# A change to a kernel

A Trainium2 kernel in Tile for eight cores. Each change is traced through the code before it is run; then its result is given, and at the end why.

## The inputs

From the reference program:

~~~python
D_MODEL = 1024
BATCH = 1
SEQ = 256
DEPTH = 2
N_A = DEPTH // 2
N_B = DEPTH - N_A
N_DENSE = (DEPTH + 1) // 2
N_MOE = DEPTH // 2
LA_HEADS = 8
LA_DK = 128
LA_DV = 128
QK_W = LA_HEADS * LA_DK
V_W = LA_HEADS * LA_DV
QKV_W = 2 * QK_W + V_W
A_PROJ_W = QKV_W + V_W + 2 * LA_HEADS
CONV_W = 4
CHUNK = 64
SW_HEADS = 16
SW_KV_HEADS = 4
SW_GROUP = SW_HEADS // SW_KV_HEADS
SW_HD = 64
Q_W = SW_HEADS * SW_HD
KV_W = SW_KV_HEADS * SW_HD
WINDOW = 128
BLOCK = 128
N_BUCKETS = 32
MAX_DIST = 128
D_FF = 3584
N_EXPERTS = 8
TOP_K = 2
EPS = 1e-6
NEG_INF = -1e30
kernel_name = "yoco_gdn_swa_sink_moe"
_drawn_inputs = setup_float32
def setup_float32(seed: int = 0) -> dict:
    key = jax.random.key(0)
    ks = iter(jax.random.split(key, 32))
    D = D_MODEL
    def nrm(shape, scale):
        return jax.random.normal(next(ks), shape, jnp.float32) * scale
    def gain(shape):
        return 1.0 + nrm(shape, 0.02)
    x = nrm((BATCH, SEQ, D), 1.0)
    a_norm = gain((N_A, D))
    a_w_in = nrm((N_A, D, A_PROJ_W), D ** -0.5)
    a_conv = nrm((N_A, CONV_W, QKV_W), CONV_W ** -0.5)
    a_log_decay = jnp.log(jax.random.uniform(next(ks), (N_A, LA_HEADS), jnp.float32, 1.0, 16.0))
    dt = jnp.exp(jax.random.uniform(next(ks), (N_A, LA_HEADS), jnp.float32,
                                    math.log(1e-3), math.log(1e-1)))
    a_dt_bias = dt + jnp.log(-jnp.expm1(-dt))
    a_out_norm = gain((N_A, LA_DV))
    a_w_out = nrm((N_A, V_W, D), V_W ** -0.5)
    kv_norm = gain((D,))
    kv_w = nrm((D, 2 * KV_W), D ** -0.5)
    k_norm = gain((SW_HD,))
    b_norm = gain((N_B, D))
    b_w_q = nrm((N_B, D, Q_W), D ** -0.5)
    q_norm = gain((N_B, SW_HD))
    b_sinks = nrm((N_B, SW_HEADS), 1.0)
    b_w_o = nrm((N_B, Q_W, D), Q_W ** -0.5)
    rel_bias = nrm((N_BUCKETS, SW_HEADS), 0.5)
    ffn_norm = gain((DEPTH, D))
    dense_w_gate = nrm((N_DENSE, D, D_FF), D ** -0.5)
    dense_w_up = nrm((N_DENSE, D, D_FF), D ** -0.5)
    dense_w_down = nrm((N_DENSE, D_FF, D), D_FF ** -0.5)
    moe_router = nrm((N_MOE, D, N_EXPERTS), D ** -0.5)
    moe_w_gate = nrm((N_MOE, N_EXPERTS, D, D_FF), D ** -0.5)
    moe_w_up = nrm((N_MOE, N_EXPERTS, D, D_FF), D ** -0.5)
    moe_w_down = nrm((N_MOE, N_EXPERTS, D_FF, D), D_FF ** -0.5)
    return {"x": x, "a_norm": a_norm, "a_w_in": a_w_in, "a_conv": a_conv,
            "a_log_decay": a_log_decay, "a_dt_bias": a_dt_bias, "a_out_norm": a_out_norm,
            "a_w_out": a_w_out, "kv_norm": kv_norm, "kv_w": kv_w, "k_norm": k_norm,
            "b_norm": b_norm, "b_w_q": b_w_q, "q_norm": q_norm, "b_sinks": b_sinks,
            "b_w_o": b_w_o, "rel_bias": rel_bias, "ffn_norm": ffn_norm,
            "dense_w_gate": dense_w_gate, "dense_w_up": dense_w_up, "dense_w_down": dense_w_down,
            "moe_router": moe_router, "moe_w_gate": moe_w_gate, "moe_w_up": moe_w_up,
            "moe_w_down": moe_w_down}
def setup_float32(seed=0):
    import zlib
    import numpy as np
    out = dict(_drawn_inputs(seed))
    spreads = {}
    factors = {'k_norm': 4.7, 'b_norm': 5.383, 'q_norm': 8.0, 'b_sinks': 22.081}
    for name, (base, spread) in spreads.items():
        noise = np.random.default_rng([zlib.crc32(name.encode()), seed]).standard_normal(out[name].shape)
        drawn = base * np.exp(spread * noise) if base else spread * noise
        out[name] = __import__('jax').numpy.asarray(drawn.astype(out[name].dtype))
    for name, factor in factors.items():
        out[name] = (out[name] * factor).astype(out[name].dtype)
    return out
def setup_inputs():
    return {k: jnp.asarray(v).astype(jnp.bfloat16) for k, v in setup_float32(0).items()}
~~~

## The kernel

This version passes the check below. Parts that the changes do not touch are left out, as marked.

~~~python
import ml_dtypes
import numpy as np
import concourse.bass as bass
from concourse import mybir
BF = mybir.dt.bfloat16
F16 = mybir.dt.float16
F32 = mybir.dt.float32
I32 = mybir.dt.int32
A = mybir.ActivationFunctionType
OP = mybir.AluOpType
AX = mybir.AxisListType
P = 128
G8 = [list(range(8))]
EPS = 1e-6
def input_shard_spec():
    a = ("core_a", "core_b", "hbm")
    return {
        "moe_w_gate": (None, a, None, None),
        "moe_w_up": (None, a, None, None),
        "moe_w_down": (None, a, None, None),
        "dense_w_gate": (None, None, a),
        "dense_w_up": (None, None, a),
# ... lines 23 to 27 left out
def _t5_bucket(dist):
    n = np.maximum(dist, 0)
    safe = np.maximum(n, 1).astype(np.float32)
    large = 16 + (np.log(safe / 16) / np.log(128 / 16) * 16).astype(np.int32)
    large = np.minimum(large, 31)
    return np.where(n < 16, n, large).astype(np.int32)
def _consts():
    i = np.arange(P)
    ident = np.eye(P)
# ... lines 37 to 43 left out
    blk = (i[:, None] // 64 == i[None, :] // 64).astype(np.float64)
# ... lines 45 to 56 left out
def kernel(tc, ins, outs):
# ... lines 58 to 67 left out
    with es:
        es.enter_context(tc.manual_schedule())
        cp = es.enter_context(tc.sbuf_pool(name="const", bufs=1))
        gp = es.enter_context(tc.sbuf_pool(name="gu", bufs=11))
        pp = es.enter_context(tc.psum_pool(name="ps", bufs=8))
        dr = es.enter_context(tc.tile_pool(name="dr", bufs=1, space=bass.MemoryType.DRAM))
        def ps(name, shape=(P, 512), dt=F32):
            return pp.tile(list(shape), dt, tag="ps", name=name)
        def gate_on(dma, on):
            tc.add_manual_dep(
                dma.ins, on.ins.name,
                mybir.DependencyInfo(mybir.DependencyClass.Sync, mybir.DependencyReason.DATA),
                reason="window")
        nc.scalar.preload_act_table_set("natural_log_exp_and_others")
        wA = es.enter_context(tc.sbuf_pool(name="watt", bufs=1))
        pools = []
        def phase(name, side="right"):
            p = tc.sbuf_pool(name=name, bufs=1, reuse_waits="tile", side=side)
            pools.append(p)
            return p.__enter__()
        def end_phase():
            pools.pop().__exit__(None, None, None)
        wD = phase("dense")
        sp = phase("gdn", "left")
        x = sp.tile([P, 2, 1024], BF, name="x", tag="x")
        c16 = cp.tile([P, c16_np.shape[1]], F16, name="c16")
        c32 = cp.tile([P, c32_np.shape[1]], F32, name="c32")
        rowsA = sp.tile([8, P], BF, name="rowsA")
        rowsB = sp.tile([16, P], BF, name="rowsB")
        rowsC = sp.tile([34, P], BF, name="rowsC")
        bc = sp.tile([P, 4], BF, name="bc")
        rb = sp.tile([32, 2], BF, name="rb")
        win = ins["a_w_in"][0]
        wba = sp.tile([P, 8, 2], BF, name="wba")
        wqkv = sp.tile([P, 8, 3, P], BF, name="wqkv")
        wz = sp.tile([P, 8, P], BF, name="wz")
        nc.gpsimd.memset(rowsB[:], 0.0)
        def cols_of(off, n):
            return win[:, bass.ds(pid * (P if n > 1 else 1) + off, n)].rearrange("(k p) f -> p k f", p=P)
# ... lines 107 to 130 left out
        xo = sp.tile([32, 1024], BF, name="xo")
        nc.sync.dma_start(out=xo[:], in_=ins["x"][0][bass.ds(pid * 32, 32), :])
        wout = sp.tile([P, 1024], BF, name="wout")
        nc.sync.dma_start(out=wout[:], in_=ins["a_w_out"][0])
        oh = sp.tile([32, 383], F16, name="oh")
        nc.sync.dma_start(out=oh[:], in_=oh_d[:, :])
        neg = sp.tile([P, 383], BF, name="neg")
        nc.sync.dma_start(out=neg[:], in_=neg_d[0:1, :].partition_broadcast(P))
        dgu = wD.tile([P, 8, 2, 448], BF, name="dgu")
        nc.sync.dma_start(out=dgu[:, :, 0, :], in_=ins["dense_w_gate"][0].rearrange("(k p) f -> p k f", p=P))
        nc.sync.dma_start(out=dgu[:, :, 1, :], in_=ins["dense_w_up"][0].rearrange("(k p) f -> p k f", p=P))
        ddn = wD.tile([P, 4, 1024], BF, name="ddn")
        nc.sync.dma_start(out=ddn[:, 0:3, :], in_=ins["dense_w_down"][0][0:384, :].rearrange("(k p) f -> p k f", p=P))
        nc.sync.dma_start(out=ddn[0:64, 3, :], in_=ins["dense_w_down"][0][384:448, :])
        wmix = wD.tile([P, 8, P], BF, name="wmix")
        wq = sp.tile([P, 8, P], BF, name="wq")
        nc.sync.dma_start(out=wq[:], in_=ins["b_w_q"][0].rearrange("(k p) f -> p k f", p=P))
        wkk = sp.tile([P, 8, 64], BF, name="wkk")
        wv = sp.tile([P, 8, 64], BF, name="wv")
# ... lines 150 to 153 left out
        wo = wA.tile([P, 1024], BF, name="wo", tag="wo")
        nc.sync.dma_start(out=wo[:], in_=ins["b_w_o"][0])
        wr = wA.tile([P, 8, 8], BF, name="wr")
# ... lines 157 to 159 left out
        def load_gu(i, on=None, js=(0, 1)):
            if js[0] == 0:
                gu.append(gp.tile([P, 2, 8, 256], BF, tag="gu", name=f"gu{i}"))
            for j in js:
                d = nc.sync.dma_start(
                    out=gu[i][:, j],
                    in_=ins[("moe_w_gate", "moe_w_up")[j]][0, 0][:, i * 256:(i + 1) * 256].rearrange("(k p) f -> p k f", p=P))
                if on is not None:
                    gate_on(d, on)
        dn_pieces = [(h, f0, f1) for h in range(2) for q in range(4) for f0, f1 in ((7 * q, 7 * q + 4), (7 * q + 4, 7 * q + 7))]
        def load_dn(on, n):
            for _ in range(n):
                h, f0, f1 = dn_pieces.pop(0)
                d = nc.sync.dma_start(
                    out=dn[h][:, f0:f1, :],
                    in_=ins["moe_w_down"][0, 0][f0 * P:f1 * P, h * 512:(h + 1) * 512].rearrange("(k p) f -> p k f", p=P))
                if on is not None:
                    gate_on(d, on)
# ... lines 178 to 180 left out
        ident = c16[:, 0:128]
        def levT(l):
            return c16[:, 128 * (1 + l):128 * (2 + l)]
# ... lines 184 to 189 left out
        onesb = cp.tile([P, P], BF, name="onesb")
        nc.vector.memset(onesb[:], 1.0)
        onesw = cp.tile([P, 512], BF, name="onesw")
        nc.vector.memset(onesw[:], 1.0)
        ones16 = cp.tile([P, P], F16, name="ones16")
        nc.vector.memset(ones16[:], 1.0)
        epsc = cp.tile([P, 1], F32, name="epsc")
        nc.vector.memset(epsc[:], EPS)
        onec = cp.tile([P, 1], F32, name="onec")
        nc.vector.memset(onec[:], 1.0)
        lnsc = cp.tile([P, 1], F32, name="lnsc")
        nc.vector.memset(lnsc[:], float(np.log(P ** -0.5)))
        identb = cp.tile([P, P], BF, name="identb")
        nc.vector.tensor_copy(identb[:], ident)
        def bcast(ap, shape):
            return ap.to_broadcast(shape)
        cols = cp.tile([P, 64], F32, name="cols")
        def gain_cols(rt, n, parts):
            prow = ps("prow", (P, 64), BF)
            nc.tensor.transpose(prow[:, 0:n], rt[:], identb[0:n, 0:n])
            for d, s0, m in parts:
                nc.vector.tensor_copy(cols[:, d:d + m], prow[:, s0:s0 + m])
        def warm(n, at=3, on=None):
            for i in range(n):
                pw = ps("pwarm")
                mm = nc.tensor.matmul(pw[:], onesb[:], onesw[:], start=True, stop=True)
                if i == at and on is not None:
                    on(mm)
        ss = sp.tile([P, 2], F32, name="ss")
        rs = sp.tile([P, 2], F32, name="rs")
        xs = sp.tile([P, 2, 1024], F16, name="xs", tag="xs")
        xnT = sp.tile([P, 8, 256], F16, name="xnT")
        warm(6)
        gain_cols(rowsA, 8, [(0, 0, 8)])
        for T in range(2):
# ... lines 225 to 233 left out
        for T in range(2):
# ... lines 235 to 251 left out
        for T in range(2):
# ... lines 253 to 255 left out
        qkvp = sp.tile([P, 3, 260], F16, name="qkvp")
        nc.gpsimd.memset(qkvp[:, :, 0:4], 0.0)
        dcw = sp.tile([P, 3, 4, P], F16, name="dcw")
        for t in range(4):
            nc.vector.tensor_scalar(dcw[:, 1, t, :], ident, cols[:, 44 + t:45 + t], None, op0=OP.mult)
        scal = cp.tile([P, 8], F32, name="scal")
        nc.vector.tensor_copy(scal[:, 0:4], bc[:])
        nc.scalar.activation(scal[:, 4:5], scal[:, 0:1], A.Exp)
        ba = sp.tile([P, 2, 2], F32, name="ba")
        nc.vector.tensor_copy(ba[:], pba[:].rearrange("p (t f) -> p f t", t=2))
        u = sp.tile([P, 2], F32, name="u")
        nc.vector.tensor_scalar(u[:], ba[:, 1, :], scal[:, 1:2], None, op0=OP.add)
        ua = sp.tile([P, 2], F32, name="ua")
# ... lines 269 to 271 left out
        beta = sp.tile([P, 2], F32, name="beta")
# ... lines 273 to 277 left out
        g = sp.tile([P, 2], F32, name="g")
        nc.vector.tensor_scalar(g[:], u[:], scal[:, 4:5], -1.0, op0=OP.mult, op1=OP.mult)
        gB = sp.tile([P, 2, P], F32, name="gB")
        bB = sp.tile([P, 2, P], F32, name="bB")
# ... lines 282 to 287 left out
        def proj(j):
            pjs[j] = ps("pj", (P, 256))
            for k in range(8):
                nc.tensor.matmul(pjs[j][:], wqkv[:, k, j, :], xnT[:, k, :], start=(k == 0), stop=(k == 7))
        pcs, esl = {}, {}
        def conv_in(j):
            nc.scalar.copy(qkvp[:, j, 4:260], pjs[j][:])
        def conv_mm(j):
            pcs[j] = ps("pc", (P, 256))
            for t in range(4):
                nc.tensor.matmul(pcs[j][:], dcw[:, j, t, :], qkvp[:, j, 1 + t:257 + t], start=(t == 0), stop=(t == 3))
        def sil_max(j):
            esl[j] = sp.tile([P, 256], F32, name=f"esil{j}")
            nc.vector.tensor_scalar(esl[j][:], pcs[j][:], -40.0, None, op0=OP.max)
        def sil_act(j, i):
            e = esl[j]
            if i == 1:
                nc.scalar.activation(e[:], e[:], A.Ln, bias=onec[:])
            else:
                nc.scalar.activation(e[:], e[:], A.Exp, scale=-1.0)
        def sil_mul(j, out):
            nc.vector.tensor_tensor(out, pcs[j][:], esl[j][:], op=OP.mult)
        def mkdcw(j):
            for t in range(4):
                nc.vector.tensor_scalar(dcw[:, j, t, :], ident, cols[:, 40 + 4 * j + t:41 + 4 * j + t], None, op0=OP.mult)
        qkvs = sp.tile([P, 2, 256], F32, name="qkvs")
        v16 = sp.tile([P, 256], F16, name="v16")
        sqb = sp.tile([P, 2, 256], BF, name="sqb")
        rqk = sp.tile([P, 2, 256], F32, name="rqk")
        qkn = sp.tile([P, 2, 256], F16, name="qkn")
# ... lines 318 to 320 left out
        def l2_sq(j):
            nc.vector.tensor_tensor(sqb[:, j, :], qkvs[:, j, :], qkvs[:, j, :], op=OP.mult)
        def l2_mm(j):
            pssd[j] = ps("pss", (P, 256))
            nc.tensor.matmul(pssd[j][:], onesb[:], sqb[:, j, :], start=True, stop=True)
        def l2_act(j, i):
            if i == 0:
                nc.scalar.activation(rqk[:, j, :], pssd[j][:], A.Ln, bias=epsc[:])
            else:
                nc.scalar.activation(rqk[:, j, :], rqk[:, j, :], A.Exp, scale=-0.5)
        def l2_mul(j):
            nc.vector.tensor_tensor(qkn[:, j, :], qkvs[:, j, :], rqk[:, j, :], op=OP.mult)
# ... lines 333 to 350 left out
        Gc = sp.tile([P, 3], F32, name="Gc")
        nc.vector.tensor_copy(Gc[:, 0:2], pGc[:])
        nc.vector.tensor_scalar(Gc[:, 2:3], Gc[:, 0:1], pG[:, 127:128], None, op0=OP.subtract)
        D = sp.tile([P, 3, P], F32, name="D")
# ... lines 355 to 364 left out
        zt = sp.tile([P, 2, P], F32, name="zt")
        pzz = ps("pzz", (P, 256))
        nc.scalar.copy(qkvp[:, 2, 4:260], pjs[2][:])
        for T in range(2):
# ... lines 369 to 371 left out
        DD = sp.tile([P, 2, 3, P], F32, name="DD", tag="xs")
        DB, DI = DD[:, 0], DD[:, 1]
# ... lines 374 to 377 left out
        AT = sp.tile([P, 3, P], F16, name="AT")
        BT = sp.tile([P, 2, 7, P], F16, name="BT", tag="x")
# ... lines 380 to 388 left out
        XX = {}
        def put(c, i, src, eng):
            t = sp.tile([P, P], F16, name=f"xx{c}{i}", bufs=2)
            if eng == "a":
                nc.scalar.copy(t[:], src)
            else:
                nc.vector.tensor_copy(t[:], src)
            XX[c, i] = t
        for c in range(2):
            py = ps("py", (P, 128))
            nc.tensor.matmul(py[:], ident, ident, start=True, stop=False)
            nc.tensor.matmul(py[:], BT[:, c, 0, :], ident, start=False, stop=True)
            z = sp.tile([P, P], F16, name=f"xx{c}1", bufs=2)
# ... lines 402 to 405 left out
        def level(l, fa, fb):
            W = {}
            for c in range(2):
                py = ps("py", (P, 128))
                nc.tensor.matmul(py[:], ident, ident, start=True, stop=False)
                nc.tensor.matmul(py[:], BT[:, c, l, :], XX[c, 0][:], start=False, stop=True)
                W[c] = sp.tile([P, P], F16, name=f"w{c}", bufs=2)
# ... lines 413 to 430 left out
        def mkbt(c):
            nc.vector.tensor_tensor(BT[:, c, 2:7, :], bcast(AT[:, c, :].unsqueeze(1), [P, 5, P]), levs[:, 2:7], op=OP.mult)
        keep = {}
        def v_tr():
            keep["ptk"] = ps("ptk", (P, 256), F16)
            for c in range(2):
                nc.tensor.transpose(keep["ptk"][:, c * 128:(c + 1) * 128], v16[:, c * 128:(c + 1) * 128], ident)
        vb = sp.tile([P, 2, P], F16, name="vb")
        def v_b(c):
            nc.scalar.activation(vb[:, c, :], keep["ptk"][:, c * 128:c * 128 + 128], A.Copy, scale=beta[:, c:c + 1])
        def at2():
            nc.vector.tensor_tensor(DB[:, 2, :], D[:, 2, :], pB[:, 128:256], op=OP.mult)
            nc.vector.tensor_tensor(AT[:, 2, :], pK[:, 256:384], DB[:, 2, :], op=OP.mult)
        def q_mm():
            keep["pQ"] = ps("pQ", (P, 384))
            for i, (a_, b_) in enumerate(((0, 0), (1, 1), (0, 1))):
                nc.tensor.matmul(keep["pQ"][:, i * 128:(i + 1) * 128], kT[:, a_ * 128:(a_ + 1) * 128],
                                 qT[:, b_ * 128:(b_ + 1) * 128], start=True, stop=True)
        aT = sp.tile([P, 3, P], F16, name="aT")
        def q_ev():
            nc.vector.tensor_tensor(aT[:], keep["pQ"][:].rearrange("p (a b) -> p a b", a=3), DI, op=OP.mult)
        ez = sp.tile([P, 256], F32, name="ez")
        def z_max():
            nc.vector.tensor_scalar(ez[:], pzz[:], -40.0, None, op0=OP.max)
        def z_act(i):
            if i == 1:
                nc.scalar.activation(ez[:], ez[:], A.Ln, bias=onec[:])
            else:
                nc.scalar.activation(ez[:], ez[:], A.Exp, scale=-1.0)
        F = lambda f, *a_: (lambda: f(*a_))
# ... lines 461 to 466 left out
        wqf = wA.tile([P, 8, P], F16, name="wqf", tag="wqf")
        nc.gpsimd.tensor_tensor(wqf[:], wq[:], bcast(cols[:, 32:40].unsqueeze(2), [P, 8, P]), op=OP.mult)
        wkf = wA.tile([P, 8, P], F16, name="wkf", tag="wkf")
        for h in range(2):
            nc.gpsimd.tensor_tensor(wkf[:, :, h * 64:h * 64 + 64], wkk[:], bcast(cols[:, 24:32].unsqueeze(2), [P, 8, 64]), op=OP.mult)
        wvf = wA.tile([P, 8, 64], F16, name="wvf", tag="wvf")
        nc.gpsimd.tensor_tensor(wvf[:], wv[:], bcast(cols[:, 24:32].unsqueeze(2), [P, 8, 64]), op=OP.mult)
        gq = cp.tile([P, 1], F32, name="gq")
        nc.vector.tensor_scalar(gq[:], cols[:, 53:54], 0.125, None, op0=OP.mult)
        wr32 = cp.tile([P, 8, 8], F32, name="wr32")
# ... lines 477 to 482 left out
        vn = sp.tile([P, 2, P], F16, name="vn")
# ... lines 484 to 488 left out
        so = sp.tile([P, 2], F32, name="so")
        osq = sp.tile([P, P], F32, name="osq")
        oz = sp.tile([P, 2, P], F16, name="oz")
        oT = sp.tile([P, 256], F16, name="oT")
        r1 = sp.tile([P, P], F16, name="r1")
# ... lines 494 to 501 left out
        def o_out(po, c):
            nc.vector.scalar_tensor_tensor(oz[:, c, :], po[:], so[:, c:c + 1], zt[:, c, :], op0=OP.mult, op1=OP.mult)
            pot = ps("pot", (P, 128), F16)
            nc.tensor.transpose(pot[:], oz[:, c, :], ident)
            if c == 0:
                nc.scalar.activation(oT[:, 0:128], pot[:], A.Copy, scale=cols[:, 52:53])
            else:
                nc.vector.tensor_scalar(oT[:, 128:256], pot[:], cols[:, 52:53], None, op0=OP.mult)
# ... lines 510 to 519 left out
        hT = cp.tile([P, 8, 32], F32, name="hT")
        TB = cp.tile([P, 2, 256], BF, name="TB")
        fbs = []
        def prep_mid():
            pxo = ps("pxo", (P, 256), BF)
            for k in range(8):
                nc.tensor.transpose(pxo[:, k * 32:(k + 1) * 32], xo[:, k * 128:(k + 1) * 128], identb[0:32, 0:32])
            nc.vector.tensor_copy(hT[:], pxo[:].rearrange("p (k t) -> p k t", k=8))
            rbB = sp.tile([32, 2, P], F16, name="rbB")
            nc.vector.tensor_copy(rbB[:], bcast(rb[:].unsqueeze(2), [32, 2, P]))
            for h in range(2):
                pb = ps("pb", (P, 383))
                nc.tensor.matmul(pb[:], rbB[:, h, :], oh[:], start=True, stop=True)
                fb = sp.tile([P, 383], BF, name="fb", bufs=2)
                fb_op = nc.vector.tensor_tensor(fb[:], pb[:], neg[:], op=OP.add)
                fbs.append(fb)
            load_gu(2, fb_op, (1,))
        def bias_bounce():
            dbs = [dr.tile([P, 383], BF, name=f"db{h}") for h in range(2)]
            for h in range(2):
                nc.sync.dma_start(out=dbs[h][:], in_=fbs[h][:])
            for h in range(2):
                fl = dbs[h][:].flatten()
                nc.sync.dma_start(out=TB[:, h, :], in_=fl[127:127 + 128 * 382].rearrange("(p s) -> p s", s=382)[:, 0:256])
        def pieces_of(nm, n, cols_, tag, dt=F16):
            return [cp.tile([P, 8, cols_(i)], dt, tag=f"{tag}{i}", name=f"{tag}{i}_{nm}") for i in range(n)]
        HV = ((0, 4), (4, 8))
        def exchange_sum(parts, nm, mid=None, after=None, add=None, cuts=HV, tail=None):
            n = len(cuts)
            src = [cp.tile([P, 8, b - a, 32], F16, tag=f"xsrc{i}", name=f"xsrc{i}") for i, (a, b) in enumerate(cuts)]
            dst = [cp.tile([P, 8, (b - a) * 32], F16, tag=f"xdst{i}", name=f"xdst{i}_" + nm) for i, (a, b) in enumerate(cuts)]
            extra, ext_fn = tail if tail is not None else ([], None)
            def sum_piece(i):
                a, b = cuts[i]
                pe = ps("pe", (P, (b - a) * 32))
                for r in range(8):
                    mm = nc.tensor.matmul(pe[:], ident, dst[i][:, r, :], start=(r == 0), stop=(r == 7))
                    if r == 0 and i == 0 and after is not None:
                        after(mm)
                pev = pe[:].rearrange("p (k t) -> p k t", t=32)
                if add is not None:
                    add(a, b, pev)
                else:
                    nc.vector.tensor_tensor(hT[:, a:b, :], hT[:, a:b, :], pev, op=OP.add)
                    nc.vector.tensor_tensor(sqo[:, a:b, :], hT[:, a:b, :], hT[:, a:b, :], op=OP.mult)
            sqo = cp.tile([P, 8, 32], BF, name="sqo")
            with tc.collective(replica_groups=G8, shared_outs=[d[:] for d in dst] + extra, sems=n + len(extra)) as cc:
                for i, (a, b) in enumerate(cuts):
                    for k in range(a, b):
                        p = parts(k)
                        pv = p.rearrange("p (s t) -> p s t", s=8)
                        if k % 2 == 0:
                            nc.vector.tensor_copy(src[i][:, :, k - a, :], pv)
                        else:
                            nc.scalar.copy(src[i][:, :, k - a, :], pv)
                    inc = cc.remote_dma_broadcast_einops(
                        dst[i][:], src[i][:].rearrange("p s k t -> p s (k t)"), remote_sem=cc.sems[i],
                        rearrange="R p S f -> S p R f")
                    cc.wait_inc(cc.sems[i], inc, acquire=[dst[i][:]])
                if mid is not None:
                    mid()
                if ext_fn is not None:
                    for i in range(n):
                        sum_piece(i)
                        ext_fn(cc, i, cc.sems[n + i])
            if ext_fn is None:
                for i in range(n):
                    sum_piece(i)
            return sqo
        def rstd_own(sq):
            pq = ps("pq", (P, 32))
            for k in range(8):
                nc.tensor.matmul(pq[:], onesb[:], sq[:, k, :], start=(k == 0), stop=(k == 7))
            r = cp.tile([P, 32], F32, name="rso")
            nc.scalar.activation(r[:], pq[:], A.Ln, bias=epsc[:], scale=1.0 / 1024)
            nc.scalar.activation(r[:], r[:], A.Exp, scale=-0.5)
            return r
        def norm_gather(base, r, nm, nwarm, on):
            hl = [cp.tile([P, 4, 32], F16, tag=f"hl{i}", name=f"hl{i}_{nm}") for i in range(2)]
            al = [cp.tile([P, 8, 4, 32], F16, tag=f"hnA{i}", name=f"hnA{i}_{nm}") for i in range(2)]
            with tc.collective(replica_groups=G8, shared_outs=[t[:].rearrange("p r k t -> p r (k t)") for t in al], sems=2) as cc:
                for i in range(2):
                    mm = nc.vector.tensor_tensor(hl[i][:], base[:, 4 * i:4 * i + 4, :], bcast(r[:].unsqueeze(1), [P, 4, 32]), op=OP.mult)
                    d = al[i][:].rearrange("p r k t -> p r (k t)")
                    inc = cc.remote_dma_broadcast_einops(d, hl[i][:].rearrange("p k t -> p (k t)"), remote_sem=cc.sems[i],
                                                         repeat="R p f -> S p R f")
                    cc.wait_inc(cc.sems[i], inc, acquire=[d])
            on(mm)
            warm(nwarm)
            return lambda k: al[k // 4][:, :, k % 4, :]
        def silu_mul(out, pg, pu, nm):
            nc.scalar.activation(out, pg, A.Silu)
            return nc.vector.tensor_tensor(out, out, pu, op=OP.mult)
        def parts1(k):
            p = ps("pw", (P, 256))
            nc.tensor.matmul(p[:], wout[:, k * 128:(k + 1) * 128], oT[:], start=True, stop=True)
            return p[:]
        sq = exchange_sum(parts1, "a", lambda: (prep_mid(), warm(2)), lambda m: load_gu(3, m, (0,)))
        bias_bounce()
# ... lines 619 to 621 left out
        dn = [dp.tile([P, 28, 512], BF, name=f"dn{h}") for h in range(2)]
        sp = phase("ffn")
        r = rstd_own(sq)
        hg = cp.tile([P, 8, 32], F32, name="hg")
        nc.gpsimd.tensor_tensor(hg[:], hT[:], bcast(cols[:, 8:16].unsqueeze(2), [P, 8, 32]), op=OP.mult)
        hnA = norm_gather(hg, r, "f", 9, lambda m: (load_gu(3, m, (1,)), load_gu(4, m)))
        actT = sp.tile([P, 4, 256], F16, name="actT")
        pgus = [None] * 4
        def up_mm(f, k0, k1):
            if k0 == 0:
                pgus[f] = [ps("pgu", (P, 256)) for j in range(2 if f < 3 else 1)]
            for j in range(2 if f < 3 else 1):
                for k in range(k0, k1):
                    w = dgu[:, k, j, f * 128:(f + 1) * 128] if f < 3 else wmix[:, k, :]
                    mm = nc.tensor.matmul(pgus[f][j][:], w, hnA(k), start=(k == 0), stop=(k == 7))
                    if f == 0 and j == 0 and k == 0:
                        for i in range(5, 7):
                            load_gu(i, mm)
                        load_gu(7, mm, (0,))
        up_mm(0, 0, 4)
        up_mm(1, 0, 4)
        for f in range(4):
# ... lines 644 to 648 left out
            sg = sp.tile([P, 256], F32, name="sg", bufs=2)
# ... lines 650 to 656 left out
        def dmm(k, f):
            K = P if f < 3 else 64
            nc.tensor.matmul(pds[k][:], ddn[0:K, f, k * 128:(k + 1) * 128], actT[0:K, f, :], start=(f == 0), stop=(f == 3))
        def parts2(k):
            if k == 0:
                for kk in range(2):
                    pds[kk] = ps("pd", (P, 256))
                    for f in range(3):
                        dmm(kk, f)
            elif k > 1:
                pds[k] = ps("pd", (P, 256))
                for f in range(3):
                    dmm(k, f)
            dmm(k, 3)
            return pds[k][:]
        sq = exchange_sum(parts2, "b", lambda: (nc.scalar.preload_act_table_set("natural_log_exp_and_others"), warm(6, 4, lambda m: load_gu(7, m, (1,)))), lambda m: load_dn(m, 1))
        end_phase()
        end_phase()
        sp = phase("att")
        r = rstd_own(sq)
        hrA = norm_gather(hT, r, "r", 9, lambda m: load_gu(8, m))
        blkb = cp.tile([P, P], BF, name="blkb")
        nc.vector.tensor_copy(blkb[:], blk16)
        qk = sp.tile([P, 2, 256], F16, name="qk")
        sq2 = sp.tile([P, 2, 256], BF, name="sq2")
        rn = sp.tile([P, 2, 256], F32, name="rn")
        pqk = {1: ps("pqk", (P, 256)), 0: ps("pqk", (P, 256))}
        for k0 in (0, 4):
            for j, w in ((1, wkf), (0, wqf)):
                for k in range(k0, k0 + 4):
                    mm = nc.tensor.matmul(pqk[j][:], w[:, k, :], hrA(k), start=(k == 0), stop=(k == 7))
                    if j == 1 and k == 0:
                        load_gu(9, mm)
                        load_dn(mm, 5)
                if k0:
                    nc.scalar.activation(sq2[:, j, :], pqk[j][:], A.Square)
        pvv = ps("pvv", (64, 256))
        vt = sp.tile([P, 2, 64], F16, name="vt")
        def v_mm(k0, k1):
            for k in range(k0, k1):
                nc.tensor.matmul(pvv[:], wvf[:, k, :], hrA(k), start=(k == 0), stop=(k == 7))
# ... lines 698 to 705 left out
        vT = sp.tile([64, 256], F16, name="vT")
        nc.scalar.copy(vT[:], pvv[:])
        pS = []
        mx = sp.tile([P, 2, 2], F32, name="mx")
        nm = sp.tile([P, 2, 2], F32, name="nm")
        den = sp.tile([P, 2, 2], F32, name="den")
        es_ = sp.tile([P, 2, 2], F32, name="es_")
        pr_ = sp.tile([P, 2, 384], F16, name="pr_")
        dg = sp.tile([P, 2, 2, P], F16, name="dg")
        PT = sp.tile([P, 2, 384], F16, name="PT")
# ... lines 716 to 724 left out
        for T in range(2):
# ... lines 726 to 756 left out
        OT = sp.tile([P, 256], F16, name="OT")
        nc.scalar.copy(OT[:], pO[:])
        def parts3(k):
            p = ps("pw3", (P, 256))
            nc.tensor.matmul(p[:], wo[:, k * 128:(k + 1) * 128], OT[:], start=True, stop=True)
            return p[:]
        sqr = exchange_sum(parts3, "c", lambda: warm(6, 4, lambda m: load_dn(m, 1)), lambda m: load_dn(m, 2))
        end_phase()
        sp = phase("moe")
        hg2 = cp.tile([P, 8, 32], F32, name="hg")
        nc.gpsimd.tensor_tensor(hg2[:], hT[:], bcast(cols[:, 16:24].unsqueeze(2), [P, 8, 32]), op=OP.mult)
        plg = ps("plg", (32, 8))
        for k in range(4):
            nc.tensor.matmul(plg[:], hT[:, k, :], wr32[:, k, :], start=(k == 0), stop=False)
        pq = ps("pq", (P, 32))
        pqc = ps("pqc", (32, 1))
        for k in range(8):
            nc.tensor.matmul(pq[:], onesb[:], sqr[:, k, :], start=(k == 0), stop=(k == 7))
        for k in range(8):
            nc.tensor.matmul(pqc[:], sqr[:, k, :], onesb[:, 0:1], start=(k == 0), stop=(k == 7))
        for k in range(4, 8):
            nc.tensor.matmul(plg[:], hT[:, k, :], wr32[:, k, :], start=False, stop=(k == 7))
        r = sp.tile([P, 32], F32, name="rmo")
        rc = sp.tile([32, 1], F32, name="rmc")
# ... lines 781 to 784 left out
        hm = sp.tile([P, 8, 32], F16, name="hm")
        nc.vector.tensor_tensor(hm[:], hg2[:], bcast(r[:].unsqueeze(1), [P, 8, 32]), op=OP.mult)
        lg = sp.tile([32, 8], F32, name="lg")
        nc.vector.tensor_scalar(lg[:], plg[:], rc[:], None, op0=OP.mult)
        top = sp.tile([32, 8], F32, name="top")
        nc.vector.max(top[:], lg[:])
        gt = sp.tile([32, 8], F32, name="gt")
        ntop = sp.tile([32, 4], F32, name="ntop")
        xtok = sp.tile([32, 1024], F16, name="xtok")
        gtk = sp.tile([32, 8], F16, name="gtk")
        gm = sp.tile([32, 8], F32, name="gm")
        pxts = []
        for hh in range(2):
            pxt = ps("pxt", (32, 512), F16)
            pxts.append(pxt)
            for k in range(4):
                nc.tensor.transpose(pxt[:, k * 128:(k + 1) * 128], hm[:, hh * 4 + k, :], ident)
        nc.vector.tensor_scalar(ntop[:, 0:1], top[:, 0:1], -1.0, None, op0=OP.mult)
        nc.scalar.activation(gt[:], lg[:], A.Exp, bias=ntop[:, 0:1])
        nc.scalar.copy(xtok[:, 0:512], pxts[0][:])
        nc.vector.scalar_tensor_tensor(gm[:], lg[:], top[:, 1:2], gt[:], op0=OP.is_ge, op1=OP.mult,
                                       accum_out=ntop[:, 1:2])
        nc.vector.reciprocal(ntop[:, 2:3], ntop[:, 1:2])
        nc.vector.tensor_scalar(gtk[:], gm[:], ntop[:, 2:3], None, op0=OP.mult)
        ev = nc.vector.tensor_copy(xtok[:, 512:1024], pxts[1][:])
        load_dn(ev, 1)
        load_gu(10, ev)
        nc.scalar.preload_act_table_set("silu_and_others")
        X = cp.tile([P, 2, 1024], F16, name="X", tag="X")
        GX = sp.tile([P, 2, 8], F16, name="GX")
        YTs = [cp.tile([P, 4, 256], F16, name=f"YT{i}", tag=f"hnA{i}") for i in range(2)]
        YT = lambda d: YTs[d // 4][:, d % 4, :]
        for t in YTs:
            nc.gpsimd.memset(t[:], 0.0)
        with tc.collective(replica_groups=G8, shared_outs=[GX[:], X[:]], sems=2) as cc:
            for i, (d_, s_) in enumerate(((GX[:], gtk[:]), (X[:], xtok[:]))):
                inc = cc.remote_dma_broadcast_einops(d_, s_, remote_sem=cc.sems[i], repeat="R (T t) c -> S (R t) T c",
                                                     sizes={"T": 2, "t": 16})
                cc.wait_inc(cc.sems[i], inc, acquire=[d_])
        warm(7)
        smb = []
        for i in range(3):
            smb.append(sp.tile([P, 2, 256], F16, name=f"smb{i}"))
            nc.gpsimd.memset(smb[-1][:], 0.0)
        m16 = sp.tile([P, 2], F16, name="m16")
        gcol = sp.tile([P, 2], F32, name="gcol")
        nc.vector.tensor_copy(gcol[:], GX[:, :, bass.ds(pid, 1)].rearrange("p a b -> p (a b)"))
        nc.vector.tensor_scalar(m16[:], gcol[:], 0.0, None, op0=OP.is_gt)
        m32 = sp.tile([P, 2], F32, name="m32")
# ... lines 834 to 839 left out
        mm = nc.tensor.matmul(ppos[:, 2:3], ones16[:], m16[:, 1:2], start=False, stop=True)
        cnt = sp.tile([1, 2], I32, name="cnt")
        nc.vector.tensor_scalar(cnt[:, 0:1], ppos[0:1, 2:3], 1.0, None, op0=OP.max)
        pos = sp.tile([P, 2], F32, name="pos")
        nc.vector.tensor_copy(pos[:], ppos[:, 0:2])
        Sel = wA.tile([P, 2, 256], BF, name="Sel", tag="wkf")
        for T in range(2):
# ... lines 847 to 856 left out
        XgT = sp.tile([P, 8, 256], BF, name="XgT")
        wide = sp.tile([1, 1], F32, name="wide")
        nc.vector.tensor_scalar(wide[:], ppos[0:1, 2:3], 128.0, 256.0, op0=OP.is_gt, op1=OP.mult)
        nc.vector.tensor_scalar(cnt[:, 1:2], wide[:], 1.0, None, op0=OP.max)
        g16 = sp.tile([P, 2], F16, name="g16")
# ... lines 862 to 870 left out
        SGT = wA.tile([P, 2, 256], BF, name="SGT", tag="wqf")
        aM = sp.tile([P, 28, 256], BF, name="aM")
# ... lines 873 to 898 left out
        gsl = sp.tile([P, 2], F32, name="gsl")
# ... lines 900 to 906 left out
        def down(d):
            py_ = ps("py_", (P, 256))
            for f in range(28):
                nc.tensor.matmul(Dp(py_[:]), dn[d // 4][:, f, (d % 4) * 128:(d % 4 + 1) * 128], Dp(aM[:, f, :]),
                                 start=(f == 0), stop=(f == 27))
            nc.scalar.activation(Da(YT(d)), Da(py_[:]), A.Copy)
        def tr(d):
            pyt = ps("pyt", (P, 256), F16)
            for s in range(2):
                nc.tensor.transpose(pyt[:, s * 128:(s + 1) * 128], YT(d)[:, s * 128:(s + 1) * 128], ident)
            Yt[d] = sp.tile([P, 256], F16, name="Yt", bufs=3)
            nc.vector.tensor_scalar(Yt[d][:, 0:128], pyt[:, 0:128], gsl[:, 0:1], None, op0=OP.mult)
            nc.vector.tensor_scalar(Yt[d][:, 128:256], pyt[:, 128:256], gsl[:, 1:2], None, op0=OP.mult)
        def comb(d):
            p = ps("pf", (P, 256))
            nc.tensor.matmul(p[:], Yt[d][:, 0:128], SGT[:, 0, :], start=True, stop=False)
            nc.tensor.matmul(D2(p[:]), Yt[d][:, 128:256], D2(SGT[:, 1, :]), start=False, stop=True)
            return p[:]
        def parts4(d):
            if d == 0:
                down(0)
                down(1)
                tr(0)
            if d + 2 < 8:
                down(d + 2)
            if d + 1 < 8:
                tr(d + 1)
            return comb(d)
        hb = sp.tile([P, 8, 32], BF, name="hb")
        ov = outs[0][0].rearrange("(r T t) c -> T r t c", T=2, t=16)
        cuts = ((0, 5), (5, 8))
        obs = [sp.tile([32, (b - a) * P], BF, name=f"ob{a}") for a, b in cuts]
        OAs = [(cp if a == 0 else wA).tile([P, 2, (b - a) * P], BF, name=f"OA{a}", tag="X" if a == 0 else "wo") for a, b in cuts]
        def add_hb(a, b, pev):
            nc.vector.tensor_tensor(hb[:, a:b, :], hT[:, a:b, :], pev, op=OP.add)
        def out_piece(cc, i, sem):
            a, b = cuts[i]
            pfo = ps("pfo", (32, (b - a) * P), BF)
            for k in range(a, b):
                nc.tensor.transpose(pfo[:, (k - a) * 128:(k - a + 1) * 128], hb[:, k, :], identb[:])
            nc.scalar.copy(obs[i][:], pfo[:])
            inc = cc.remote_dma_broadcast_einops(OAs[i][:], obs[i][:], remote_sem=sem, repeat="R (T t) c -> S (R t) T c",
                                                 sizes={"T": 2, "t": 16})
            cc.wait_inc(sem, inc, acquire=[OAs[i][:]])
        exchange_sum(parts4, "d", lambda: warm(3), add=add_hb, cuts=cuts, tail=([t[:] for t in OAs], out_piece))
        for i, (a, b) in enumerate(cuts):
            for T in range(2):
                (nc.sync, nc.scalar)[T].dma_start(out=ov[T][:, :, a * P:b * P], in_=OAs[i][:, T, :])
        end_phase()
        dnp.__exit__(None, None, None)
~~~

## The check

Each version is built for the chip and then run in the instruction-level simulator with its race detector on. The run must end, and the outputs must be finite and agree with the reference within bounds. A version can fail by a data race, a semaphore race, a deadlock, NaN or inf, wrong values, a read of memory that it has not written, or a refusal by the build. The simulator fills memory that was never written with NaN and refuses most reads of bytes that still belong to an earlier tile. Tile gives a tile its slot at its first write; tiles of one tag take their slots in the order in which the code first writes them, while other ready work may be reordered; a deadlock over slots is found when the kernel is built. The race detector takes semaphore waits and drains, with what follows from them, as order. Queue order serves between TensorE's matmuls and transposes, except in the row-tile case below; on another engine it does not order a compute instruction's write after an earlier compute instruction's read, whatever the distance. It also counts as data races, when nothing orders them, two engines on one PSUM bank and 32-partition quadrant, reads included; two matmuls from different row tiles of one tiling mode into one bank and quadrant; and two Pool instructions in which different Q7 cores both read or both write the same 16 partitions, the cores being counted from each operand's start partition. A wait on an engine's compute instruction covers its earlier compute instructions. Most reads of SBUF or PSUM bytes last written under another tensor's name are refused, padding included.

## Change 1, to the kernel above

~~~diff
--- before.py
+++ after.py
@@ -533,7 +533,6 @@
                 fb = sp.tile([P, 383], BF, name="fb", bufs=2)
                 fb_op = nc.vector.tensor_tensor(fb[:], pb[:], neg[:], op=OP.add)
                 fbs.append(fb)
-            load_gu(2, fb_op, (1,))
         def bias_bounce():
             dbs = [dr.tile([P, 383], BF, name=f"db{h}") for h in range(2)]
             for h in range(2):
@@ -541,50 +540,47 @@
             for h in range(2):
                 fl = dbs[h][:].flatten()
                 nc.sync.dma_start(out=TB[:, h, :], in_=fl[127:127 + 128 * 382].rearrange("(p s) -> p s", s=382)[:, 0:256])
-        def pieces_of(nm, n, cols_, tag, dt=F16):
-            return [cp.tile([P, 8, cols_(i)], dt, tag=f"{tag}{i}", name=f"{tag}{i}_{nm}") for i in range(n)]
         HV = ((0, 4), (4, 8))
-        def exchange_sum(parts, nm, mid=None, after=None, add=None, cuts=HV, tail=None):
+        blk = [None]
+        def send(j, d, src_, **kw):
+            cc, sems = blk[0][1:]
+            inc = cc.remote_dma_broadcast_einops(d, src_, remote_sem=sems[j], **kw)
+            cc.wait_inc(sems[j], inc, acquire=[d])
+        def close():
+            blk[0][0].close()
+            blk[0] = None
+        def exchange_sum(parts, nm, more, mid=None, on_ev=None, add=None, cuts=HV, piece=None):
             n = len(cuts)
-            src = [cp.tile([P, 8, b - a, 32], F16, tag=f"xsrc{i}", name=f"xsrc{i}") for i, (a, b) in enumerate(cuts)]
-            dst = [cp.tile([P, 8, (b - a) * 32], F16, tag=f"xdst{i}", name=f"xdst{i}_" + nm) for i, (a, b) in enumerate(cuts)]
-            extra, ext_fn = tail if tail is not None else ([], None)
-            def sum_piece(i):
-                a, b = cuts[i]
+            src = [(cp if i < 2 else wA).tile([P, 8, b - a, 32], F16, tag=("xsrc0", "xsrc1", "wvf")[i], name=f"xsrc{i}") for i, (a, b) in enumerate(cuts)]
+            dst = [cp.tile([P, 8, (b - a) * 32], F16, tag=("xdst0", "xdst1", "TB")[i], name=f"xdst{i}_" + nm) for i, (a, b) in enumerate(cuts)]
+            st = ExitStack()
+            cc = st.enter_context(tc.collective(replica_groups=G8, shared_outs=[d[:] for d in dst] + more, sems=n + len(more)))
+            blk[0] = (st, cc, cc.sems)
+            sqo = cp.tile([P, 8, 32], BF, name="sqo")
+            for i, (a, b) in enumerate(cuts):
+                for k in range(a, b):
+                    p = parts(k)
+                    pv = p.rearrange("p (s t) -> p s t", s=8)
+                    if k % 2 == 0:
+                        nc.vector.tensor_copy(src[i][:, :, k - a, :], pv)
+                    else:
+                        ev = nc.scalar.copy(src[i][:, :, k - a, :], pv)
+                send(i, dst[i][:], src[i][:].rearrange("p s k t -> p s (k t)"), rearrange="R p S f -> S p R f")
+            if on_ev is not None:
+                on_ev(ev)
+            if mid is not None:
+                mid()
+            for i, (a, b) in enumerate(cuts):
                 pe = ps("pe", (P, (b - a) * 32))
                 for r in range(8):
-                    mm = nc.tensor.matmul(pe[:], ident, dst[i][:, r, :], start=(r == 0), stop=(r == 7))
-                    if r == 0 and i == 0 and after is not None:
-                        after(mm)
+                    nc.tensor.matmul(pe[:], ident, dst[i][:, r, :], start=(r == 0), stop=(r == 7))
                 pev = pe[:].rearrange("p (k t) -> p k t", t=32)
                 if add is not None:
                     add(a, b, pev)
+                    piece(i)
                 else:
                     nc.vector.tensor_tensor(hT[:, a:b, :], hT[:, a:b, :], pev, op=OP.add)
                     nc.vector.tensor_tensor(sqo[:, a:b, :], hT[:, a:b, :], hT[:, a:b, :], op=OP.mult)
-            sqo = cp.tile([P, 8, 32], BF, name="sqo")
-            with tc.collective(replica_groups=G8, shared_outs=[d[:] for d in dst] + extra, sems=n + len(extra)) as cc:
-                for i, (a, b) in enumerate(cuts):
-                    for k in range(a, b):
-                        p = parts(k)
-                        pv = p.rearrange("p (s t) -> p s t", s=8)
-                        if k % 2 == 0:
-                            nc.vector.tensor_copy(src[i][:, :, k - a, :], pv)
-                        else:
-                            nc.scalar.copy(src[i][:, :, k - a, :], pv)
-                    inc = cc.remote_dma_broadcast_einops(
-                        dst[i][:], src[i][:].rearrange("p s k t -> p s (k t)"), remote_sem=cc.sems[i],
-                        rearrange="R p S f -> S p R f")
-                    cc.wait_inc(cc.sems[i], inc, acquire=[dst[i][:]])
-                if mid is not None:
-                    mid()
-                if ext_fn is not None:
-                    for i in range(n):
-                        sum_piece(i)
-                        ext_fn(cc, i, cc.sems[n + i])
-            if ext_fn is None:
-                for i in range(n):
-                    sum_piece(i)
             return sqo
         def rstd_own(sq):
             pq = ps("pq", (P, 32))
@@ -594,19 +590,18 @@
             nc.scalar.activation(r[:], pq[:], A.Ln, bias=epsc[:], scale=1.0 / 1024)
             nc.scalar.activation(r[:], r[:], A.Exp, scale=-0.5)
             return r
-        def norm_gather(base, r, nm, nwarm, on):
+        def gather_tiles(nm):
+            al = [cp.tile([P, 8, 4, 32], F16, tag=f"hnA{i}", name=f"hnA{i}_{nm}") for i in range(2)]
+            return al, [t[:].rearrange("p r k t -> p r (k t)") for t in al]
+        def norm_gather(al, base, r, nm, nwarm, on):
             hl = [cp.tile([P, 4, 32], F16, tag=f"hl{i}", name=f"hl{i}_{nm}") for i in range(2)]
-            al = [cp.tile([P, 8, 4, 32], F16, tag=f"hnA{i}", name=f"hnA{i}_{nm}") for i in range(2)]
-            with tc.collective(replica_groups=G8, shared_outs=[t[:].rearrange("p r k t -> p r (k t)") for t in al], sems=2) as cc:
-                for i in range(2):
-                    mm = nc.vector.tensor_tensor(hl[i][:], base[:, 4 * i:4 * i + 4, :], bcast(r[:].unsqueeze(1), [P, 4, 32]), op=OP.mult)
-                    d = al[i][:].rearrange("p r k t -> p r (k t)")
-                    inc = cc.remote_dma_broadcast_einops(d, hl[i][:].rearrange("p k t -> p (k t)"), remote_sem=cc.sems[i],
-                                                         repeat="R p f -> S p R f")
-                    cc.wait_inc(cc.sems[i], inc, acquire=[d])
+            for i in range(2):
+                mm = nc.vector.tensor_tensor(hl[i][:], base[:, 4 * i:4 * i + 4, :], bcast(r[:].unsqueeze(1), [P, 4, 32]), op=OP.mult)
+                send(2 + i, al[1][i], hl[i][:].rearrange("p k t -> p (k t)"), repeat="R p f -> S p R f")
+            close()
             on(mm)
             warm(nwarm)
-            return lambda k: al[k // 4][:, :, k % 4, :]
+            return lambda k: al[0][k // 4][:, :, k % 4, :]
         def silu_mul(out, pg, pu, nm):
             nc.scalar.activation(out, pg, A.Silu)
             return nc.vector.tensor_tensor(out, out, pu, op=OP.mult)
@@ -614,8 +609,8 @@
             p = ps("pw", (P, 256))
             nc.tensor.matmul(p[:], wout[:, k * 128:(k + 1) * 128], oT[:], start=True, stop=True)
             return p[:]
-        sq = exchange_sum(parts1, "a", lambda: (prep_mid(), warm(2)), lambda m: load_gu(3, m, (0,)))
-        bias_bounce()
+        alf = gather_tiles("f")
+        sq = exchange_sum(parts1, "a", alf[1], lambda: (prep_mid(), warm(2)), lambda m: (load_gu(2, m, (1,)), load_gu(3, m, (0,))))
         end_phase()
         dp = phase("dn", "left")
         dnp = pools.pop()
@@ -624,7 +619,7 @@
         r = rstd_own(sq)
         hg = cp.tile([P, 8, 32], F32, name="hg")
         nc.gpsimd.tensor_tensor(hg[:], hT[:], bcast(cols[:, 8:16].unsqueeze(2), [P, 8, 32]), op=OP.mult)
-        hnA = norm_gather(hg, r, "f", 9, lambda m: (load_gu(3, m, (1,)), load_gu(4, m)))
+        hnA = norm_gather(alf, hg, r, "f", 9, lambda m: (bias_bounce(), load_gu(3, m, (1,)), load_gu(4, m)))
         actT = sp.tile([P, 4, 256], F16, name="actT")
         pgus = [None] * 4
         def up_mm(f, k0, k1):
@@ -669,12 +664,14 @@
                     dmm(k, f)
             dmm(k, 3)
             return pds[k][:]
-        sq = exchange_sum(parts2, "b", lambda: (nc.scalar.preload_act_table_set("natural_log_exp_and_others"), warm(6, 4, lambda m: load_gu(7, m, (1,)))), lambda m: load_dn(m, 1))
+        alr = gather_tiles("r")
+        sq = exchange_sum(parts2, "b", alr[1], lambda: (nc.scalar.preload_act_table_set("natural_log_exp_and_others"), warm(6)),
+                          lambda m: (load_gu(7, m, (1,)), load_dn(m, 1)))
         end_phase()
         end_phase()
         sp = phase("att")
         r = rstd_own(sq)
-        hrA = norm_gather(hT, r, "r", 9, lambda m: load_gu(8, m))
+        hrA = norm_gather(alr, hT, r, "r", 9, lambda m: load_gu(8, m))
         blkb = cp.tile([P, P], BF, name="blkb")
         nc.vector.tensor_copy(blkb[:], blk16)
         qk = sp.tile([P, 2, 256], F16, name="qk")
@@ -760,7 +757,9 @@
             p = ps("pw3", (P, 256))
             nc.tensor.matmul(p[:], wo[:, k * 128:(k + 1) * 128], OT[:], start=True, stop=True)
             return p[:]
-        sqr = exchange_sum(parts3, "c", lambda: warm(6, 4, lambda m: load_dn(m, 1)), lambda m: load_dn(m, 2))
+        X = cp.tile([P, 2, 1024], F16, name="X", tag="X")
+        GX = cp.tile([P, 2, 8], F16, name="GX")
+        sqr = exchange_sum(parts3, "c", [GX[:], X[:]], lambda: warm(6), lambda m: load_dn(m, 3))
         end_phase()
         sp = phase("moe")
         hg2 = cp.tile([P, 8, 32], F32, name="hg")
@@ -810,18 +809,14 @@
         load_dn(ev, 1)
         load_gu(10, ev)
         nc.scalar.preload_act_table_set("silu_and_others")
-        X = cp.tile([P, 2, 1024], F16, name="X", tag="X")
-        GX = sp.tile([P, 2, 8], F16, name="GX")
+        for i, (d_, s_) in enumerate(((GX[:], gtk[:]), (X[:], xtok[:]))):
+            send(2 + i, d_, s_, repeat="R (T t) c -> S (R t) T c", sizes={"T": 2, "t": 16})
+        close()
         YTs = [cp.tile([P, 4, 256], F16, name=f"YT{i}", tag=f"hnA{i}") for i in range(2)]
         YT = lambda d: YTs[d // 4][:, d % 4, :]
         for t in YTs:
             nc.gpsimd.memset(t[:], 0.0)
-        with tc.collective(replica_groups=G8, shared_outs=[GX[:], X[:]], sems=2) as cc:
-            for i, (d_, s_) in enumerate(((GX[:], gtk[:]), (X[:], xtok[:]))):
-                inc = cc.remote_dma_broadcast_einops(d_, s_, remote_sem=cc.sems[i], repeat="R (T t) c -> S (R t) T c",
-                                                     sizes={"T": 2, "t": 16})
-                cc.wait_inc(cc.sems[i], inc, acquire=[d_])
-        warm(7)
+        warm(10)
         smb = []
         for i in range(3):
             smb.append(sp.tile([P, 2, 256], F16, name=f"smb{i}"))
@@ -934,21 +929,23 @@
             return comb(d)
         hb = sp.tile([P, 8, 32], BF, name="hb")
         ov = outs[0][0].rearrange("(r T t) c -> T r t c", T=2, t=16)
-        cuts = ((0, 5), (5, 8))
+        cuts = ((0, 4), (4, 6), (6, 8))
         obs = [sp.tile([32, (b - a) * P], BF, name=f"ob{a}") for a, b in cuts]
-        OAs = [(cp if a == 0 else wA).tile([P, 2, (b - a) * P], BF, name=f"OA{a}", tag="X" if a == 0 else "wo") for a, b in cuts]
+        OAs = [(wA if a == 4 else cp).tile([P, 2, (b - a) * P], BF, name=f"OA{a}", tag={0: "X", 4: "wo", 6: "hg"}[a]) for a, b in cuts]
         def add_hb(a, b, pev):
             nc.vector.tensor_tensor(hb[:, a:b, :], hT[:, a:b, :], pev, op=OP.add)
-        def out_piece(cc, i, sem):
+        def out_piece(i):
             a, b = cuts[i]
             pfo = ps("pfo", (32, (b - a) * P), BF)
             for k in range(a, b):
                 nc.tensor.transpose(pfo[:, (k - a) * 128:(k - a + 1) * 128], hb[:, k, :], identb[:])
-            nc.scalar.copy(obs[i][:], pfo[:])
-            inc = cc.remote_dma_broadcast_einops(OAs[i][:], obs[i][:], remote_sem=sem, repeat="R (T t) c -> S (R t) T c",
-                                                 sizes={"T": 2, "t": 16})
-            cc.wait_inc(sem, inc, acquire=[OAs[i][:]])
-        exchange_sum(parts4, "d", lambda: warm(3), add=add_hb, cuts=cuts, tail=([t[:] for t in OAs], out_piece))
+            if i == 1:
+                nc.vector.tensor_copy(obs[i][:], pfo[:])
+            else:
+                nc.scalar.copy(obs[i][:], pfo[:])
+            send(3 + i, OAs[i][:], obs[i][:], repeat="R (T t) c -> S (R t) T c", sizes={"T": 2, "t": 16})
+        exchange_sum(parts4, "d", [t[:] for t in OAs], lambda: warm(2), add=add_hb, cuts=cuts, piece=out_piece)
+        close()
         for i, (a, b) in enumerate(cuts):
             for T in range(2):
                 (nc.sync, nc.scalar)[T].dma_start(out=ov[T][:, :, a * P:b * P], in_=OAs[i][:, T, :])
~~~

### Trace

1. The diff, hunk by hunk.
 - `prep_mid` loses `load_gu(2, fb_op, (1,))`.
 - `pieces_of` goes. `blk`, `send` and `close` arrive. `exchange_sum` opens its collective on an `ExitStack` and leaves it open, with `sems=n + len(more)`. Piece 2 takes tags "wvf" (pool `wA`) and "TB" (pool `cp`).
 - `norm_gather` takes tiles made by `gather_tiles` and sends on semaphores 2 and 3.
 - `bias_bounce()` moves from before `end_phase()` to the `on` callback of the first `norm_gather`.
 - Exchange b: `alr` is made first, and the loads are gated on `ev`.
 - Exchange c: `X` and `GX` are made first, with `GX` moving from `sp` to `cp`, and `load_dn(m, 3)`.
 - The moe sends move ahead of the YT memsets, and `warm(7)` becomes `warm(10)`.
 - The last exchange has three cuts, and OA tags "X", "wo" and "hg". One eviction moves to VectorE.

2. Loads. Does gu keep its order? Slot 2 gets j=1 from `load_gu(2, m, (1,))`, then `load_gu(3, m, (0,))` appends tile 3, later `(1,)` and `load_gu(4, m)`. The order of first writes is unchanged. dn pieces: exchange b pops 1, then 5, and exchange c pops 3 where it popped 1+2. The total over 16 pieces is the same. `ev` is the ScalarE copy at k=7, which exists for HV. Closed.

3. Semaphore indices. Exchanges a, b and c have n=2 and two extras, so 4 semaphores: pieces use 0 and 1, `send(2 + i, ...)` uses 2 and 3. Exchange d has n=3 and three OAs, so 6: pieces use 0 to 2 and `send(3 + i, ...)` uses 3 to 5. Each semaphore carries one send and one `wait_inc`. No index is used twice in a block, so no wait can be met by another send's increments.

4. Nesting. Is a second collective opened while one is open? a closes in `norm_gather` f, b in `norm_gather` r, c after the `GX`/`X` sends, d after `exchange_sum(parts4, ...)`. Each close precedes the next open. The old d already summed inside its block with `acquire=[dst[i][:]]`, and the sums of a to c now follow the same form: the `pe` matmuls follow the acquire of the exact tile they read.

5. Could a peer write a second-stage tile too early? `hnA*_f` has no predecessor. `hnA*_r` replaces f, whose reads are the `up_mm` matmuls, all written before exchange b. `parts2` reads `actT` and `ddn` only. `X` and `GX` are fresh. In d, "X" was read while building `XgT`, "wo" in `parts3`, "hg" by the `hm` multiply, "TB" in attention, all earlier. No old reader sits inside the block that needs the slot, so no slot cycle appears.

6. Sizes. xsrc2 is 8·2·32·2 = 1024 B, and `wvf` is 8·64·2 = 1024 B. xdst2 is 8·64·2 = 1024 B, and TB is 2·256·2 = 1024 B. OA0 is 2·512·2 = 2048 B within X's 4096. OA4 is 1024 B within wo's 2048. OA6 is 1024 B, and hg is 8·32·4 = 1024 B. xsrc0 and xdst0 shrink from 2560 to 2048 B each, and `GX` adds 32 B to `cp`. `cp` does not grow.

7. Legality and PSUM. `nc.vector.tensor_copy(obs[1][:], pfo[:])` reads bf16 PSUM from VectorE. The Trainium skill's PSUM page allows VectorE reads of any dtype at a multiple of its element size. The target is SBUF. `pfo` is at most 32×512 bf16, 1024 B, one bank. `pe` for cut 2 is 64 fp32. The `ps` ring keeps its order: `parts`, `mid`, `pe`, `pfo`. Every `YT` read in the last loop still follows the memset and `down`.

8. Engine neighbours. The YT memsets on GpSimd now follow the moe sends. They overwrite the slots of `hnA*_r`, last read by the q, k and v matmuls. Those were received and acquired in the block closed at `norm_gather` r, so no remote write is outstanding there. `warm(10)` is spread over fresh `ps` tiles.

9. `bias_bounce`. It runs `nc.sync.dma_start(out=dbs[h][:], in_=fbs[h][:])`. Who owns `fbs[h]`? `prep_mid` makes `fb = sp.tile([P, 383], BF, name="fb", bufs=2)` while `sp` is the "gdn" phase on the left. Before the change the call stood ahead of `end_phase()`. Now the sequence is: `exchange_sum` a, `end_phase()` (pops gdn), `dp = phase("dn", "left")`, the `dn` tiles, `sp = phase("ffn")`, `rstd_own`, `norm_gather`, `close()`, `on(mm)` and only then the bounce. Both DMAs read tiles of a pool that has exited.

10. Who reuses those bytes? `dn` is two tiles of 28·512·2 = 28672 B, 57344 B from the same left edge as gdn. `fb` was allocated late in gdn (after x, xs and xnT at 4096 each, wqkv at 6144, and many more), so its offset is tens of KiB in. That falls inside `dn` or near its end, though the exact offset cannot be formed with lines left out. The first `dn` write is `load_dn(m, 1)` in exchange b, gated on `ev`, a ScalarE copy.

11. Does anything else order the bounce reads before that write? Both go out on the sync queue, but the Trainium skill's DMA page says placing two DMAs on one queue does not order them, and that an earlier one may be unfinished. The TB loads wait for the bounce. `ev` depends on the dense matmuls, not on `dbs`. Tile's own wait for a reused tile can carry it. If that wait is fixed by what gdn had accessed when it exited, the two bounce DMAs are outside it.

12. Could the values themselves go wrong? The bounce is issued a whole dense FFN before `load_dn`, so the bytes would normally still hold fb, and the bias would be right. The exposure is the missing order, or a refusal of an access to an exited pool, rather than a wrong number.

13. Weighing. Semaphores, slots, sizes and the new tags close. The one access left open in this trace is the read of `fbs[h]` after its pool has ended, with `dn` loaded into the same side later. If the reuse wait takes in late accesses, the version runs clean. If not, that wait does not order the DMA read of `fb` and the DMA write of `dn`. The forecast leans to a data race there, with a refusal at build or a scheduling cycle as lesser forms of the same fault.

Verdict before the run: it fails with a data race (chance of passing: 42 in 100).

### Result

The version passed the check.

## Why change 1 passed

A near version was refused by the build:

~~~text
ValueError: Not enough space for pool "gdn" with 59.40625 kb per partition, max_allocated=0 in MemoryType.SB. There was 58.40625 kb per partition left
Pool allocated at kernel.py:101
~~~

From that version to this one:

~~~diff
--- before.py
+++ after.py
@@ -552,6 +552,6 @@
         def exchange_sum(parts, nm, more, mid=None, on_ev=None, add=None, cuts=HV, piece=None):
             n = len(cuts)
-            src = [cp.tile([P, 8, b - a, 32], F16, tag=f"xsrc{i}", name=f"xsrc{i}") for i, (a, b) in enumerate(cuts)]
-            dst = [cp.tile([P, 8, (b - a) * 32], F16, tag=f"xdst{i}", name=f"xdst{i}_" + nm) for i, (a, b) in enumerate(cuts)]
+            src = [(cp if i < 2 else wA).tile([P, 8, b - a, 32], F16, tag=("xsrc0", "xsrc1", "wvf")[i], name=f"xsrc{i}") for i, (a, b) in enumerate(cuts)]
+            dst = [cp.tile([P, 8, (b - a) * 32], F16, tag=("xdst0", "xdst1", "TB")[i], name=f"xdst{i}_" + nm) for i, (a, b) in enumerate(cuts)]
             st = ExitStack()
             cc = st.enter_context(tc.collective(replica_groups=G8, shared_outs=[d[:] for d in dst] + more, sems=n + len(more)))
@@ -932,5 +932,5 @@
         cuts = ((0, 4), (4, 6), (6, 8))
         obs = [sp.tile([32, (b - a) * P], BF, name=f"ob{a}") for a, b in cuts]
-        OAs = [(wA if a == 4 else cp).tile([P, 2, (b - a) * P], BF, name=f"OA{a}", tag={0: "X", 4: "wo", 6: "hl"}[a]) for a, b in cuts]
+        OAs = [(wA if a == 4 else cp).tile([P, 2, (b - a) * P], BF, name=f"OA{a}", tag={0: "X", 4: "wo", 6: "hg"}[a]) for a, b in cuts]
         def add_hb(a, b, pev):
             nc.vector.tensor_tensor(hb[:, a:b, :], hT[:, a:b, :], pev, op=OP.add)
~~~

The tightest place is space, and the tags decide it. With cuts `((0, 4), (4, 6), (6, 8))`, a third `xsrc` and a third `xdst` appear, 8·2·32·2 = 1024 B each. The passing version puts them in slots already paid for: `("xsrc0", "xsrc1", "wvf")[i]` and `("xdst0", "xdst1", "TB")[i]`, both 1024 B. `OA6`, 2·256·2 = 1024 B, takes "hg", 8·32·4 = 1024 B.

The near version used `xsrc2`, `xdst2` and "hl", three new tags in `cp` (the existing ones are `hl0` and `hl1`). That is 3 KiB more per partition, and the message shows "gdn" short by 59.40625 − 58.40625 = 1 KiB. This version therefore leaves about 61.40625 KiB, 2 KiB to spare. The deciding rule, which the message bears out, is that each tag reserves `bufs` times the room of its largest tile, and later pools get the rest.

The late bounce also holds. `load_dn` comes after it in the code, and under `reuse_waits="tile"` a write into reclaimed bytes waits for the old tile's accessors. The clean run agrees; how a late access is recorded is not printed, so that part is likely rather than shown.

On a chip. No chip run of this version is shown, and a pass in the simulator leaves that open.

The trace in hindsight. Steps 12 and 13 went wrong. Step 11 asked whether the wait "is fixed by what gdn had accessed when it exited" and left it open. Step 12 then spoke of "the missing order" as if it were found, and step 13 turned the unanswered question into the forecast "leans to a data race there". That a pool's exit freezes the list of accessors was assumed and never tested.

The code traces both bounce DMAs, `bias_bounce()` in the first `on(mm)`, before any write to `dn`, whose first in the printed lines is `load_dn(m, 1)` in exchange b. A release that depends on all of a tile's accessors therefore includes them. `ev` was rightly rejected as ordering.

Step 6 recounts correctly: `cp` loses 2·512 B and gains 32 B. It closed the space risk by measuring each new tile against the existing tile whose tag it takes, which is what the near version shows to matter. Step 5 states the last reads of "X" and "TB" as fact though those lines are left out. The race forecast in step 13 was not in the passing version, as the detector reported nothing.

To carry over. When a change adds pieces to an exchange, check for each tag whether it names an existing slot at least as large, since a near-miss such as "hl" beside "hl0" opens a new one. When a read moves past a pool's end, check whether it is still traced before the first write to the reclaimed bytes.
